# A change to a kernel

A Trainium2 kernel in raw Bass. Each change is traced through the code before it is run; then its result is given, and at the end why.

## The inputs

From the reference program:

~~~python
D_MODEL = 1024
BATCH = 1
SEQ = 512
DEPTH = 1
DEC_BATCH = 8
DEC_SEQ = 1
PAST_LEN = 4096
PAGE_SIZE = 128
MIX_WIDTH = D_MODEL
POOL_WIDTH = MIX_WIDTH // 2
POOL_GROUPS = 4
POOL_GROUP_DIM = POOL_WIDTH // POOL_GROUPS
POOL_WINDOWS = (2, 4, 8, 16)
POOL_BUF = max(POOL_WINDOWS) - 1
MLSTM_WIDTH = MIX_WIDTH - POOL_WIDTH
MLSTM_HEADS = 4
MLSTM_HEAD_DIM = MLSTM_WIDTH // MLSTM_HEADS
MLSTM_CHUNK = 64
N_MEM = 256
CA_HEADS = 4
CA_HEAD_DIM = D_MODEL // CA_HEADS
N_GROUPS = 4
EXPERTS_PER_GROUP = 4
N_EXPERTS = N_GROUPS * EXPERTS_PER_GROUP
TOP_K = 2
D_EXPERT = D_MODEL // 4
ALPHA = (2 * DEPTH) ** 0.25
BETA = (8 * DEPTH) ** -0.25
LN_EPS = 1e-5
GATE_OFF = POOL_WIDTH + 4 * MLSTM_WIDTH
IN_COLS = GATE_OFF + 2 * MLSTM_HEADS
kernel_name = "hymba_pool_mlstm_memxattn_hmoe_step"
F32 = jnp.float32
~~~

The reference program's inputs, by name, type and shape:

~~~text
x_prompt: float32 [1, 512, 1024]
x_sample: float32 [8, 1, 1024]
mem_prompt: float32 [1, 256, 1024]
cache_pool: float32 [1, 8, 15, 512]
state_mlstm_C: float32 [1, 8, 4, 128, 128]
state_mlstm_n: float32 [1, 8, 4, 128]
state_mlstm_m: float32 [1, 8, 4]
cache_mem_k: float32 [1, 8, 256, 4, 256]
cache_mem_v: float32 [1, 8, 256, 4, 256]
emb_ln_g: float32 [1024]
emb_ln_b: float32 [1024]
w_in: float32 [1, 1024, 2568]
b_i: float32 [1, 4]
b_f: float32 [1, 4]
pool_w: float32 [1, 4, 128, 128]
pool_scale: float32 [1, 512]
mlstm_norm_g: float32 [1, 512]
w_out: float32 [1, 1024, 1024]
ln1_g: float32 [1, 1024]
ln1_b: float32 [1, 1024]
ca_wq: float32 [1, 1024, 1024]
ca_wk: float32 [1, 1024, 1024]
ca_wv: float32 [1, 1024, 1024]
ca_wo: float32 [1, 1024, 1024]
ln2_g: float32 [1, 1024]
ln2_b: float32 [1, 1024]
w_gr: float32 [1, 1024, 4]
b_gr: float32 [1, 4]
w_er: float32 [1, 1024, 16]
b_er: float32 [1, 16]
w_gate: float32 [1, 16, 1024, 256]
w_up: float32 [1, 16, 1024, 256]
w_down: float32 [1, 16, 256, 1024]
ln3_g: float32 [1, 1024]
ln3_b: float32 [1, 1024]
~~~

## The kernel

This version passes the check below. Parts that the changes do not touch are left out, as marked.

~~~python
import numpy as np
import concourse.bass as bass
from concourse import mybir
from contextlib import ExitStack
F32 = mybir.dt.float32
BF16 = mybir.dt.bfloat16
U32 = mybir.dt.uint32
I32 = mybir.dt.int32
ALU = mybir.AluOpType
ACT = mybir.ActivationFunctionType
AX = mybir.AxisListType.X
D = 1024
NP_, NS = 512, 8
NTOK = NP_ + NS
TR = 128
# ... lines 16 to 18 left out
PROMPT = [0, 1, 2, 4]
NQT = len(PROMPT)
LAST_NORM = [3, 0, 1, 2, 4]
KC = D // 128
H, HD = 4, 128
# ... lines 24 to 70 left out
def constants():
# ... lines 72 to 89 left out
    for p in range(NFULL, NPASS):
        for n, lane, count, rank in PASS[p]:
            i = SORT0 + p - NFULL
            c[lane:lane + count, i] = LOADS[n]
            c[lane:lane + count, i + KCOL + NSORT] = (rank + np.arange(count)) * NE
# ... lines 95 to 102 left out
def layer_kernel(nc, a, o):
    (o_xp, o_xs, o_ppool, o_pC, o_pn, o_pm, o_pmk, o_pmv, o_spool, o_sC, o_sn, o_sm) = o
    ctx = ExitStack()
    with ctx:
        def sb(name, shape, dt=F32):
            return ctx.enter_context(nc.sbuf_tensor(name, shape, dt))
        def sem(name):
# ... lines 110 to 117 stand in the diff
        lst_d = dram("lst_d", [NE * R, LW], U32)
        y_d = dram("y_d", [2 * NTOK, D])
        lst_e = lst_d.rearrange("(r e) w -> r e w", e=NE)
        y_choice = y_d.rearrange("(c t) d -> c t d", c=2)
        xn = sb("xn", [128, NT, D])
        xT = sb("xT", [128, KC, NTOK])
        wring = sb("wring", [128, WR, KC, 512])
        con = sb("con", [128, COLS])
        gb = sb("gb", [128, 2, D])
        mkT = sb("mkT", [128, KC, NM])
        mv = sb("mv", [128, 2, D])
        poolw = sb("poolw", [128, 4, 128])
        wg = sb("wg", [128, 8 * KC + 24])
        wr = sb("wr", [128, 20 * KC + 12])
        smp = sb("smp", [128, 2560])
        colv = sb("colv", [128, 16])
        gcol = sb("gcol", [128, 32])
        wcol = sb("wcol", [128, NQT, H])
        st = sb("st", [128, 12])
        st_samples = sb("st_samples", [NS, 12])
        st_of = lambda t: st_samples if t == SAMPLES else st
        agg = sb("agg", [128, 2])
        rstd = sb("rstd", [128, NT])
        half = colv[:, 12:16]
        hst = sb("hst", [128, NT, 6])
        hagg = sb("hagg", [128, NT, 2])
        den = sb("den", [128, 2, NQT])
        P = sb("P", [128, 21038])
        sg8 = sb("sg8", [NS, 64])
        onesb = sb("onesb", [TR, TR], BF16)
        trib = sb("trib", [TR, TR], BF16)
        ps = [ctx.enter_context(nc.psum_tensor(f"ps{i}", [128, 512], F32)) for i in range(8)]
        RING_A, RING_D, MBANK = ps[0:3], ps[3:6], ps[6:8]
        ident = con[:, 0:128]
        invc = con[:, 256:320].rearrange("p (g c) -> p g c", g=4)
        def view(lo, n, pat=None, **kw):
            v = P[:, lo:lo + n]
            return v.rearrange(pat, **kw) if pat else v
# ... lines 156 to 159 left out
        sgT = view(6304, 2080, "p (h c) -> p h c", h=4)
        vn = view(8384, 2064, "p (t h c) -> p t h c", t=NQT, h=H)
        pst = view(10964, 1280)
# ... lines 163 to 174 stand in the diff
        mkn = view(16878 + 2048, 2048, "p (m d) -> p m d", m=2)
        parts = view(10964, NTOK)
        memT = view(2144, 2048, "p (k m) -> p k m", k=KC)
        WIDE = NTOK - 256
        quarter = lambda lo: view(lo, 1024, "p (k c) -> p k c", k=4)
        token_sum = lambda lo: view(lo, 4 * WIDE, "p (k c) -> p k c", k=4)
        wide = lambda lo: view(lo, WIDE)
        wsums = {"q": (11484, 12508, 13532), "k": (8384, 9408, 14556), "v": (11484, 12508, 13532),
                 "wq0": (4096, 5120, 15854), "wq1": (4096, 5120, 15854)}
        wsums = {name: [quarter(lo) for lo in los] for name, los in wsums.items()}
# ... lines 185 to 194 left out
        irow, frow, brow, mrow, trow, zrow = [P[0:4, 16878 + 520 * i:16878 + 520 * (i + 1)] for i in range(6)]
        masks_of = [smp[:, 0:512], gb[:, 0, 512:D], gb[:, 1, 512:D], view(16366, 512)]
        sums0 = masks_of[3]
        kw = gb[:, 0, 0:512].rearrange("p (t k) -> p t k", t=NQT)
        stateT, stateC, state_n = qT[:, :, 0:HD], qT[:, :, HD:2 * HD], qT[:, :, 2 * HD:2 * HD + 1]
# ... lines 200 to 218 left out
        late_samples = P[0:NS, NT * D:(NT + 1) * D]
# ... lines 220 to 230 left out
        qsn, ksn, vsn, n0 = [smp[0:NS, 512 * i:512 * (i + 1)] for i in range(1, 5)]
        qs2 = smp[0:NS, 0:D]
        ctxs = smp[:, 2048:2304]
        cross_rows = smp[0:NS, 1120:1120 + D]
# ... lines 235 to 243 stand in the diff
        Mb16 = sb("Mb16", [TR, NT, NE], BF16)
        dst = sb("dst", [TR, 2, NT], U32)
# ... lines 246 to 248 left out
        flag = sb("flag", [1, 1], I32)
        early_rows = smp[:, 2480:2480 + NFULL - 1].bitcast(U32)
        numbers = sb("numbers", [128, NT, 2], BF16)
# ... lines 252 to 258 left out
        eps = sb("eps", [128, 1])
        act_full, act_free, dve_full, dve_free = sem("act_full"), sem("act_free"), sem("dve_full"), sem("dve_free")
# ... lines 261 to 281 left out
        GATES_EXP, SCORES_EXP, CONTEXT_COPIED = 1, 2, 3
        CHOSEN, INDEXED, FLAGGED = 1, 2, 3
# ... lines 284 to 289 stand in the diff
        sq2_out, kq_done = sem("sq2_out"), sem("kq_done")
        qb_in = [sem(f"qb_in{i}") for i in range(4)]
# ... lines 292 to 321 left out
        BLOCKS = [("wk0", wcols(a["ca_wk"], 0)), ("wk1", wcols(a["ca_wk"], 512)),
# ... lines 323 to 329 left out
        BI = {name: i for i, (name, _) in enumerate(BLOCKS)}
# ... lines 331 to 362 left out
        def factors(name):
# ... lines 364 to 366 left out
            lo, hi = xT[:, 0:4, :], xT[:, 4:8, :]
# ... lines 368 to 382 left out
        def _(pe):
# ... lines 384 to 530 left out
            for k in range(KC):
                for h in range(H):
                    last = mm(bk[32 * h:32 * h + NS, 0:HD], xT[:, k, NP_:NTOK], w[:, k, h * HD:h * HD + HD], start=(k == 0), stop=(k == KC - 1))
            last.then_inc(act_full, 1)
            sample_values = na[0]
            at["sample values"] = sample_values
# ... lines 537 to 542 left out
            for t in range(NQT):
                nc.tensor.transpose(bk[:, 4 * t:4 * t + 4], irow[:, t * TR:t * TR + TR], ident[0:4, 0:4])
                nc.tensor.transpose(bk[:, 16 + 4 * t:20 + 4 * t], trow[:, t * TR:t * TR + TR], ident[0:4, 0:4])
            nc.tensor.transpose(bk[0:NS, 40:44], irow[:, NP_:NTOK], ident[0:4, 0:4])
            nc.tensor.transpose(bk[0:NS, 44:48], frow[:, NP_:NTOK], ident[0:4, 0:4]).then_inc(dve_full, 1)
            at["gcol"] = nd[0]
            for src in (qT, kT):
                bk = bank_d()
                for h in range(H):
                    last = nc.tensor.transpose(bk[0:NS, h * 128:h * 128 + 128], src[:, h, NP_:NTOK], ident)
# ... lines 553 to 560 stand in the diff
                offs.append(offs[-1] + NP_ - t * TR)
            def scores(h):
                for t in range(NQT):
# ... lines 564 to 567 left out
                for t in range(NQT):
                    last = nc.tensor.transpose(bk[:, t * 128:t * 128 + 128], kT[:, h, t * TR:t * TR + TR], ident)
                last.then_inc(dve_full, 1)
                at["keys", h] = nd[0]
            def numerators(h):
                for j in range(NQT):
                    pe.wait_ge(sel_done, NQT * h + j + 1)
                    bk = bank_a()
                    for i in range(j + 1):
                        c0 = offs[i] + (j - i) * TR
                        last = mm(bk[:, 0:HD + 1], pst[:, c0:c0 + TR], vn[:, i, h, :], start=(i == 0), stop=(i == j))
                    last.then_inc(act_full, 1)
                at["numerators", h] = na[0]
            def state(h):
                pe.wait_ge(dve_free, at["keys", h])
                bk = bank_a()
                for i in range(NQT):
# ... lines 585 to 587 left out
            def transpose_state(h):
                pe.wait_ge(act_free, at["state", h])
                nc.tensor.transpose(bank_a()[:, 0:HD], stateT[:, h, :], ident).then_inc(act_full, 1)
# ... lines 591 to 681 left out
            pe.wait_ge(cq_done, NS)
# ... lines 683 to 919 left out
            def turn_rows(p):
# ... lines 921 to 924 left out
                for q in range(2):
                    for j in range(4):
                        kk = 4 * q + j
# ... lines 928 to 999 left out
            with pe.If(over > 0):
                with pe.Fori(0, NE) as e:
                    pe.wait_ge(ov_w, e * 48 + 48)
                    for c in range(NCH):
                        n = e * NCH + c
                        pe.wait_ge(ov_x, n * 16 + 16)
                        for q in range(2):
                            for j in range(4):
                                kk = 4 * q + j
# ... lines 1009 to 1023 left out
        def _(sp):
            def block_load(i):
                if i >= WR:
                    sp.wait_ge(*used[i - WR])
                sp.dma_start(wring[:, i % WR], BLOCKS[i][1]).then_inc(blk_in[i % WR], 16)
# ... lines 1029 to 1047 left out
            block_load(1)
# ... lines 1049 to 1052 left out
            sp.dma_start(gb[:, 0, :], a["emb_ln_g"].partition_broadcast(128)).then_inc(emb_in, 16)
            sp.dma_start(gb[:, 1, :], a["emb_ln_b"].partition_broadcast(128)).then_inc(emb_in, 16)
            block_load(2)
            sp.dma_start(cache, a["cache_pool"][0].rearrange("b r c -> (b r) c")).then_inc(cache_in, 16)
            for i in range(3, BI["wc0"] + 1):
                block_load(i)
            sp.wait_ge(act_full, at["pool"])
            for i in range(2):
                sp.wait_ge(c_out[i], 64)
            for n in range(2):
# ... lines 1063 to 1072 stand in the diff
                kv_load(b - 1)
            kv_load(NS - 1)
            kv_load(NS)
# ... lines 1076 to 1112 left out
            with sp.If(over > 0):
                sp.wait_ge(x_out, 16)
                sp.wait_ge(half_out, 16)
                sp.wait_ge(rows_out, 16 * NQT)
# ... lines 1117 to 1121 left out
                with sp.Fori(0, NE) as e:
# ... lines 1123 to 1126 left out
                    for c in range(NCH):
# ... lines 1128 to 1131 left out
                        sp.dma_start(list1.bitcast(U32).unsqueeze(1), lst_e[c * C:c * C + C, bass.ds(e, 1), :]).then_inc(ov_idx, 16)
# ... lines 1133 to 1143 left out
                sp.wait_ge(x_out, 16 + 16 * NT)
            sp.wait_ge(x_out, 16)
            sp.wait_ge(half_out, 16)
# ... lines 1147 to 1153 stand in the diff
            sp.wait_ge(mv_out, 64)
            sp.wait_ge(un_out, 48)
            sp.wait_ge(sn_out, 16)
        @block.scalar
        def _(act):
# ... lines 1159 to 1166 left out
            def link(ins):
                steps[0] += 1
                ins.then_inc(act_step, 1)
                act.wait_ge(act_step, steps[0])
            act.dma_start(ident, a["consts"][:, 0:128]).then_inc(ident_in, 16)
            for m in range(2):
                bk = full()
                A(memT[:, 0:4, m * 128:m * 128 + 128], bk[:, :].rearrange("p (k c) -> p k c", k=4), ACT.Copy).then_inc(act_free, 1)
            act.dma_start(con[:, 128:COLS], a["consts"][:, 128:COLS]).then_inc(con_in, 16)
            def take_memory(name, hf, m):
                dstn = mkn if name == "k" else mv
                bk = full()
                A(dstn[:, m, hf * 512:hf * 512 + 512], bk[:, :], ACT.Copy).then_inc(act_free, 1)
# ... lines 1180 to 1182 left out
            def take_keys(m):
                for q in range(2):
                    bk = full()
                    A(mkT[:, 4 * q:4 * q + 4, m * 128:m * 128 + 128], bk[:, :].rearrange("p (k c) -> p k c", k=4), ACT.Copy).then_inc(act_free, 1)
            def take_x(t):
                n = rows_of(t)
                for q in range(2):
                    bk = full()
                    A(xT[:, 4 * q:4 * q + 4, START[t]:START[t] + n], bk[:, 0:4 * n].rearrange("p (k c) -> p k c", k=4), ACT.Copy).then_inc(act_free, 1)
# ... lines 1192 to 1204 left out
            for c0, cn in GRP:
                bk = full()
                A(parts[:, c0:c0 + cn], bk[:, 0:cn], ACT.Copy).then_inc(act_free, 1)
            def copy_first(name, scale, before=None):
                n = parts_width(name, 1)
                for i in range(2):
# ... lines 1211 to 1213 left out
                    A(u1[name][i][:, 0:n], part_bank(name, 1, i)[:, 0:n], ACT.Copy, scale=scale).then_inc(part_copied, 1)
# ... lines 1215 to 1227 left out
            A(trow[:, 0:NP_], trow[:, 0:NP_], ACT.Exp, scale=-1.0).then_inc(rows_act, 1)
# ... lines 1229 to 1236 left out
            def take_projection(dstn, cts, scale, groups=GRP, off=0):
                for ct in cts:
                    for c0, cn in groups:
                        bk = full()
                        A(dstn[:, ct, off + c0:off + c0 + cn], bk[:, 0:cn], ACT.Copy, scale=scale).then_inc(act_free, 1)
            def weights(h):
                act.wait_ge(mb_full, 16 * H)
                mb = masks_of[h]
                act.wait_ge(dve_free, at["gcol"])
                for t in range(NQT):
# ... lines 1247 to 1250 left out
            def take_numerators(h):
                if h >= 2:
                    act.wait_ge(dve_full, at["heads", h - 2])
                for j in range(NQT):
                    bk = full()
                    A(hn[:, h % 2, j, :], bk[:, 0:HD + 1], ACT.Copy).then_inc(act_free, 1)
            def take_state(h):
                bk = full()
                A(qT[:, h, 0:HD], bk[:, 0:HD], ACT.Copy)
                A(state_n[:, h, :], bk[:, HD:HD + 1], ACT.Copy).then_inc(act_free, 1)
# ... lines 1261 to 1266 stand in the diff
                        bk = full()
                        A(sgT[:, ct, c0:c0 + cn], bk[:, 0:cn], ACT.Exp, scale=-1.0).then_inc(act_free, 1)
            def finish_og(cts):
# ... lines 1270 to 1272 left out
                A(x, x, ACT.Exp, scale=-1.0).then_inc(sig_done, 1)
            weights(0)
            act.wait_ge(samples_dve, GATES_DIFFER)
            A(sg8[:, 12:20], sg8[:, 12:20], ACT.Exp)
            A(sg8[:, 20:24], sg8[:, 8:12], ACT.Exp, scale=-1.0).then_inc(samples_act, 1)
            take_og((0, 1))
# ... lines 1279 to 1301 stand in the diff
                    A(mixT[:, g, c0:c0 + cn], bk[:, 0:cn], ACT.Copy, scale=colv[:, g:g + 1]).then_inc(act_free, 1)
            def take_sample_rows(dstn):
                bk = full()
                for g in range(4):
                    last = A(dstn[:, 256 * g:256 * g + 256], bk[32 * g:32 * g + NS, 0:256], ACT.Copy)
# ... lines 1307 to 1317 left out
            for q in range(2):
                bk = full()
                A(qs2[:, q * 512:q * 512 + 512], bk[0:NS, :], ACT.Copy).then_inc(act_free, 1)
            def take_context(h, ec, group):
                c0, cn = group
                bk = full()
                A(ctxT[:, 2 * h + ec, c0:c0 + cn], bk[:, 0:cn], ACT.Copy).then_inc(act_free, 1)
            def scale_probs(n):
                act.wait_ge(inv_done, n + 1)
# ... lines 1327 to 1333 stand in the diff
                A(Er[:, n % 4, :], bk[:, 0:NM], ACT.Exp, bias=mx4[:, n % 4:n % 4 + 1], accum_out=mx4[:, 4 + n % 4:5 + n % 4]).then_inc(act_free, 1)
                if n >= 1:
# ... lines 1336 to 1343 left out
            A(Es, RING_D[(at["sample scores"] - 1) % 3][0:32, 0:NM], ACT.Exp, bias=mx4[0:32, 0:1], accum_out=mx4[0:32, 4:5]).then_inc(samples_act, 1)
# ... lines 1345 to 1350 left out
            def route_exp(n):
                r = rt[0:rows_of(n), n, :]
                act.wait_ge(rt_dve, 2 * n + 1)
                A(r[:, 20:24], r[:, 20:24], ACT.Exp, accum_out=r[:, 92:93]).then_inc(rt_act, 1)
# ... lines 1355 to 1363 left out
            def turn_x(t):
                n = rows_of(t)
                act.wait_ge(x2_ready, t + 1)
                A(xturn[0:n, t], xn[0:n, t, :].rearrange("p (q k) -> p k q", k=KC), ACT.Copy).then_inc(x2_turned, 1)
# ... lines 1368 to 1379 left out
            A(ctxs, MBANK[0][:, 0:CE], ACT.Copy).then_inc(samples_act, 1)
# ... lines 1381 to 1401 left out
            def expert_in(p):
                act.wait_ge(xgT_full, 2 * p + 1)
                A(xgT[:, p % 3, 0:4, :], ps[0][:, :].rearrange("p (k c) -> p k c", k=4), ACT.Copy).then_inc(xgT_act, 1)
            def expert_exp(p):
# ... lines 1406 to 1408 left out
                A(sgm, GU[p % 2][:, 0:DE], ACT.Exp, scale=-1.0).then_inc(sgm_ready, 1)
            def expert_hidden(p):
                act.wait_ge(hT_full, p + 1)
                A(hT[:, p % 2], HT[p % 2][:, 0:2 * C].rearrange("p (f c) -> p f c", f=2), ACT.Copy).then_inc(hT_ready, 1)
            def expert_out(p):
# ... lines 1414 to 1417 left out
                A(ysb[:, p % 3, 0:512], ps[4][:, :], ACT.Copy, scale=entry(p)[:, 1:2]).then_inc(y_act, 1)
            act.wait_ge(x2_out, 16 * NT)
            for q in range(2):
                act.wait_ge(xgT_full, q + 1)
                A(xgT[:, 0, 4 * q:4 * q + 4, :], ps[6 + q][:, :].rearrange("p (k c) -> p k c", k=4), ACT.Copy).then_inc(xgT_act, 1)
            for p in range(NPASS):
# ... lines 1424 to 1427 left out
                if p == 0:
                    expert_in(1)
                    for t in range(NT):
                        n = rows_of(t)
                        A(xn[0:n, t, :], xn[0:n, t, :], ACT.Copy, scale=ALPHA).then_inc(xa_ready, 1)
# ... lines 1433 to 1445 left out
            for i, t in enumerate(LAST_NORM):
# ... lines 1447 to 1449 left out
                A(squares[0:n, :], xn[0:n, t, :], ACT.Square, bias=mean3[0:n, t:t + 1], accum_out=square3[0:n, t:t + 1]).then_inc(x3_square, 1)
                act.wait_ge(x3_square, i + 2)
                A(r, square3[0:n, t:t + 1], ACT.Sqrt, scale=1.0 / D, bias=eps[0:n, :]).then_inc(x3_root, 1)
                if i < NT - 1:
                    act.wait_ge(x3_rstd, i + 1)
                    act.wait_ge(x3_centred, i + 1)
                    A(centred3[0:n, t, :], centred3[0:n, t, :], ACT.Copy, scale=r).then_inc(x3_scaled, 1)
# ... lines 1457 to 1459 left out
            with act.If(over > 0):
                act.wait_ge(y_full, NPASS)
                with act.Fori(0, NE * NCH) as n:
                    act.wait_ge(ov_pe, n * 4 + MULTIPLIED)
                    A(sgm, GU[0][:, 0:DE], ACT.Exp, scale=-1.0).then_inc(ov_sg, 1)
                act.wait_ge(x_in, 80 + 16 * NT)
                for t in range(NT):
                    n = rows_of(t)
                    turned = centred3[0:n, t, :].rearrange("p (k q) -> p k q", k=KC)
                    A(xn[0:n, t, :].rearrange("p (q k) -> p k q", k=KC), turned, ACT.Copy, scale=ALPHA).then_inc(xa_ready, 1)
                for i, t in enumerate(LAST_NORM):
                    n = rows_of(t)
                    act.wait_ge(x3_mean, NT + i + 1)
                    A(squares[0:n, :], xn[0:n, t, :], ACT.Square, bias=mean3[0:n, t:t + 1], accum_out=square3[0:n, t:t + 1]).then_inc(x3_square, 1)
                    act.wait_ge(x3_square, NT + i + 2)
                    A(rstd[0:n, t:t + 1], square3[0:n, t:t + 1], ACT.Sqrt, scale=1.0 / D, bias=eps[0:n, :]).then_inc(x3_root, 1)
        @block.vector
        def _(dve):
# ... lines 1478 to 1485 left out
            def link(ins):
                steps[0] += 1
                ins.then_inc(dve_step, 1)
                dve.wait_ge(dve_step, steps[0])
# ... lines 1490 to 1518 left out
            def sum_weights(name, n, after=None):
# ... lines 1520 to 1524 left out
                if n == 1:
                    dve.wait_ge(blk_in[BI[name] % WR], 16 * (BI[name] // WR + 1))
# ... lines 1527 to 1535 left out
            def sum_tokens(name, cols, done, last):
                lo, hi = xT[:, 0:4, :], xT[:, 4:8, :]
# ... lines 1538 to 1547 left out
            def add_part(name, p, i, dst, part, scale):
# ... lines 1549 to 1552 left out
                V.scalar_tensor_tensor(dst, src, scale, part, ALU.mult, ALU.add).then_inc(part_added, 1)
# ... lines 1554 to 1623 left out
            dve.wait_ge(act_full, at["sample values"])
# ... lines 1625 to 1630 left out
            V.tensor_copy(sg8[:, 0:8], bk[0:NS, 40:48]).then_inc(dve_free, 1)
            bk = full()
            V.tensor_copy(qsn, bk[0:NS, :]).then_inc(dve_free, 1)
# ... lines 1634 to 1640 stand in the diff
            link(V.tensor_tensor(sg8[:, 8:12], sg8[:, 24:28], sg8[:, 0:4], ALU.max))
            link(V.tensor_tensor(sg8[:, 12:16], sg8[:, 0:4], sg8[:, 8:12], ALU.subtract))
            V.tensor_tensor(sg8[:, 16:20], sg8[:, 24:28], sg8[:, 8:12], ALU.subtract).then_inc(samples_dve, 1)
            offs = [0]
            for t in range(NQT):
                offs.append(offs[-1] + NP_ - t * TR)
            def products(h):
                for t in range(NQT):
                    bk = full()
                    dve.wait_ge(wexp_done, NQT * h + t + 1)
# ... lines 1651 to 1653 left out
                for t in range(NQT):
# ... lines 1655 to 1659 left out
            v4 = lambda x: x.rearrange("p (h c) -> p h c", h=H)
            b4 = lambda x: x.unsqueeze(2).broadcast_to([NS, H, HD])
            pr = P[0:NS, 14830:14830 + 512]
            link(V.tensor_tensor(pr, qsn, ksn, ALU.mult))
            link(V.tensor_reduce(sg8[:, 32:36], v4(pr), AX, ALU.add))
# ... lines 1665 to 1674 left out
            V.tensor_tensor(n0, n0, ksn, ALU.add).then_inc(samples_dve, 1)
            link(V.tensor_tensor(v4(vsn), v4(vsn), b4(sg8[:, 32:36]), ALU.mult))
            def head_norm1(h):
# ... lines 1678 to 1685 left out
                V.tensor_tensor(x[:, :, 0:HD], x[:, :, 0:HD], d0.unsqueeze(2).broadcast_to([128, NQT, HD]), ALU.mult).then_inc(scaled_done, 1)
            def head_statistics(h):
                x = hn[:, h % 2]
                dve.wait_ge(scaled_done, h + 1)
                for t in range(NQT):
                    last = V.bn_stats(hst[:, t, :], x[:, t, 0:HD])
                link(last)
                for t in range(NQT):
                    last = V.bn_aggr(hagg[:, t, :], hst[:, t, :])
                last.then_inc(hs_var, 1)
            def head_norm2(h):
                dve.wait_ge(hs_rstd, h + 1)
                dve.wait_ge(hs_var, h + 1)
                for t in range(NQT):
                    x = hn[:, h % 2, t, 0:HD]
                    last = V.scalar_tensor_tensor(x, x, hagg[:, t, 0:1], den[:, 1, t:t + 1].broadcast_to([128, HD]), ALU.subtract, ALU.mult)
                last.then_inc(hn_ready, 1)
            def take_heads(h):
                bk = full()
# ... lines 1705 to 1714 stand in the diff
                V.tensor_copy(un[0:NPOOL + NS, 256 * i:256 * i + 256], bk[0:NPOOL + NS, 0:256]).then_inc(dve_free, 1)
            def pool_diff(g):
# ... lines 1717 to 1729 left out
                V.scalar_tensor_tensor(us, csum[:, g, :], 1.0 / w, us, ALU.mult, ALU.subtract).then_inc(dif_done, 1)
            head_norm1(0)
# ... lines 1732 to 1756 stand in the diff
            pool_diff(0)
# ... lines 1758 to 1764 stand in the diff
                n = rows_of(t)
                V.tensor_copy(rt[0:n, t, 0:20], bk[0:n, 0:20]).then_inc(dve_free, 1)
# ... lines 1767 to 1778 left out
            def residual_samples(rows, signal):
                dve.wait_ge(act_free, at[rows])
                x = xn[0:NS, SAMPLES, :]
                link(V.scalar_tensor_tensor(x, x, ALPHA, mixed_rows if rows == "mixed rows" else cross_rows, ALU.mult, ALU.add))
# ... lines 1783 to 1794 stand in the diff
                last = V.bn_stats(hst[0:NS, h, :], vsn[:, h * HD:h * HD + HD])
            link(last)
            for h in range(H):
                last = V.bn_aggr(hagg[0:NS, h, :], hst[0:NS, h, :])
            last.then_inc(hs_var, 1)
            dve.wait_ge(hs_rstd, H + 1)
            dve.wait_ge(hs_var, H + 1)
            for h in range(H):
                x = vsn[:, h * HD:h * HD + HD]
# ... lines 1804 to 1807 left out
            for h in range(H):
                last = V.scalar_tensor_tensor(mixT[:, 4 + h, NP_:NTOK], bk[:, h * NS:h * NS + NS], colv[:, 4 + h:5 + h], sgT[:, h, NP_:NTOK], ALU.mult, ALU.mult)
            last.then_inc(dve_free, 1)
            residual(4, x1_ready, between=[lambda n=n: sum_weights("wq0", n) for n in (1, 2, 3)])
# ... lines 1812 to 1818 stand in the diff
            sum_tokens("wq0", (256, WIDE), TOKENS["wq0"] + 4, False)
            add_parts("wq1", 2, qcT[:, 4:8, :], CE ** -0.5)
# ... lines 1821 to 1829 left out
            NQ = NQT * 4
# ... lines 1831 to 2106 left out
            for i, t in enumerate(LAST_NORM):
# ... lines 2108 to 2111 left out
                for q in range(2):
                    lo, hi = q * 512, q * 512 + 512
# ... lines 2114 to 2120 left out
                    V.tensor_tensor_reduce(out=x[:, lo:hi], in0=x[:, lo:hi], in1=total_q, scale=1.0, scalar=0.0,
                                           op0=ALU.add, op1=ALU.add, accum_out=part3[0:n, t, q:q + 1]).then_inc(row_parts, 1)
# ... lines 2123 to 2128 left out
                if i == NT - 1:
# ... lines 2130 to 2132 left out
                    for lo, hi in ((0, 512), (512, D)):
                        V.scalar_tensor_tensor(centred[:, lo:hi], centred[:, lo:hi], r, gb[0:n, 1, lo:hi], ALU.mult, ALU.add).then_inc(last_ready, 1)
# ... lines 2135 to 2170 left out
        def _(pool):
            G = nc.gpsimd
            steps = [0]
            def link(ins):
                steps[0] += 1
                ins.then_inc(pool_step, 1)
                pool.wait_ge(pool_step, steps[0])
# ... lines 2178 to 2192 left out
            pool.dma_start(sg8[:, 28:32], a["state_mlstm_m"][0]).then_inc(st_in, 16)
            pows = [0]
            def norm_rstd(t):
# ... lines 2196 to 2200 left out
                G.tensor_tensor(x, x, half[0:n, 0:1], ALU.pow).then_inc(rstd_ready, 1)
# ... lines 2202 to 2211 left out
            G.memset(tokz[:, :, :, 1:2], 0.0)
            for w in (0, 2):
                G.iota(tokz[:, :, :, w].bitcast(I32), pattern=[[0, R // 128], [0, NE]], base=NOROW, channel_multiplier=0).then_inc(memset_done, 1)
            pool.wait_ge(memset_done, 2)
            pool.dma_start(lst_d.rearrange("(p r) w -> p (r w)", p=128), tokz.bitcast(U32).rearrange("p j e w -> p (j e w)")).then_inc(lst_zero, 16)
            def masks(h):
                offs = [0]
                for t in range(NQT):
                    offs.append(offs[-1] + NP_ - t * TR)
                for t in range(NQT):
                    pool.wait_ge(dve_free, at["scores", h, t])
                    blk = pst[:, offs[t]:offs[t] + TR]
                    G.affine_select(blk, blk, pattern=[[1, TR]], compare_op=ALU.is_ge, fill=0.0, base=0, channel_multiplier=-1).then_inc(sel_done, 1)
            def head_rstd(h, n, m):
                pool.wait_ge(hs_var, h + 1)
                link(G.tensor_scalar(den[0:n, 1, 0:m], hagg[0:n, 0:m, 1:2].rearrange("p t c -> p (t c)"), LN_EPS, None, ALU.add))
                G.tensor_tensor(den[0:n, 1, 0:m], den[0:n, 1, 0:m], half[0:n, 0:m], ALU.pow).then_inc(hs_rstd, 1)
            def state_out(h):
# ... lines 2230 to 2251 stand in the diff
            link(G.memset(zeros, 0.0))
            pool.wait_ge(blk_in[BI["v"] % WR], 16 * (BI["v"] // WR + 1))
            zero_rows = y_d.rearrange("(p r) (c k) -> p (r c) k", p=104, k=256)
            pool.dma_start(zero_rows, zeros[0:104].unsqueeze(1).broadcast_to(list(zero_rows.shape))).then_inc(zero_out, 16)
            pool.dma_start(o_xp[0, 0:(NQT - 1) * TR, :], a["ln3_b"][0].partition_broadcast((NQT - 1) * TR)).then_inc(beta_out, 16)
            pool.dma_start(o_xs.rearrange("b one d -> (b one) d"), a["ln3_b"][0].partition_broadcast(NS)).then_inc(beta_out, 16)
# ... lines 2258 to 2262 left out
            for h in range(H):
                pool.dma_start(masks_of[h], mask_d[h].partition_broadcast(128)).then_inc(mb_full, 16)
            pool.wait_ge(*used[BI["k"]])
            G.memset(vn[:, :, :, HD:HD + 1], 1.0).then_inc(memset_done, 1)
            pool.wait_ge(*used[BI["v"]])
            G.memset(uT[:, :, 0:PADC], 0.0).then_inc(memset_done, 1)
# ... lines 2269 to 2316 stand in the diff
                norm_rstd(t)
            pool.wait_ge(x1_ready, NT)
# ... lines 2319 to 2326 stand in the diff
                x = kvr[:, b % 3]
                G.tensor_tensor(x, x, qb[:, b % 4:b % 4 + 1].broadcast_to([128, 2, D]), ALU.mult).then_inc(kq_done, 1)
            pool.wait_ge(sq2_out, 16)
            pool.wait_ge(dve_free, at["probs", 4 * NQT - 1])
            G.memset(paz, 0.0).then_inc(tok_ready, 1)
            for w, second in ((0, 0), (2, NTOK)):
                G.iota(tokg[:, 0:SAMPLES, :, w].bitcast(I32), pattern=[[TR, SAMPLES], [second, 2]], base=0, channel_multiplier=1).then_inc(tok_ready, 1)
                for t in (SAMPLES, 4):
                    G.iota(tokg[:, t, :, w].bitcast(I32), pattern=[[second, 2]], base=START[t], channel_multiplier=1).then_inc(tok_ready, 1)
# ... lines 2336 to 2406 left out
            with pool.If(over > 0):
# ... lines 2408 to 2410 left out
                def step(i, done):
                    G.tensor_tensor(turn[:, i:i + 1], turn[:, 3:4], turn[:, 3:4], ALU.mult).then_inc(done, 1)
# ... lines 2413 to 2442 left out
~~~

## The check

Each version is built for the chip and then run in the instruction-level simulator with its race detector on. The run must end, and the outputs must be finite and agree with the reference within bounds. A version can fail by a data race, a semaphore race, a deadlock, NaN or inf, wrong values, a read of memory that it has not written, or a refusal by the build. The simulator fills memory that was never written with NaN and refuses most reads of bytes that still belong to an earlier tile.

## Change 1, to the kernel above

~~~diff
--- before.py
+++ after.py
@@ -110,8 +110,8 @@
             return ctx.enter_context(nc.semaphore(name))
         def dram(name, shape, dt=F32):
             return nc.dram_tensor(name, shape, dt, kind="Internal").ap()
-        qk_d = dram("qk_d", [NS, 1024])
-        swc_d = dram("swc_d", [NS, H])
+        qk_d = dram("qk_d", [NS, H, 2 * HD])
+        swc_d = dram("swc_d", [H, NS])
         sq2_d = dram("sq2_d", [NS, D])
         x2_d = dram("x2_d", [NTOK, D])
         mask_d = dram("mask_d", [H, NP_])
@@ -163,12 +163,11 @@
         pp = view(12484, 1056, "p (b c) -> p b c", b=2)
         hn = view(13540, 1032, "p (b t c) -> p b t c", b=2, t=NQT)
         mixed_rows = P[0:NS, 13540:13540 + D]
-        BUF = (1, 0, 1, 0, 0, 1, 1, 1)
-        earlier = lambda b: BUF[:b].count(BUF[b])
-        Cs = [view(lo, 512, "p (h k) -> p h k", h=H) for lo in (16878, 14830)]
-        qk_b = [view(lo + 512, 1024) for lo in (16878, 14830)]
-        Cq_b = [x[:, 0:512].rearrange("p (h k) -> p h k", h=H) for x in qk_b]
-        Ck_b = [x[:, 512:1024].rearrange("p (h k) -> p h k", h=H) for x in qk_b]
+        PAIR = lambda b: b // 2 % 2
+        Cs = [view(lo, 512, "p (j k) -> p j k", j=4) for lo in (14830, 15598, 16878, 17646)]
+        q_rows, k_rows = [[view(lo + 512 + 128 * i, 128).unsqueeze(1) for lo in (14830, 15598, 16878, 17646)] for i in range(2)]
+        qk_rows = [view(lo + 512, 256) for lo in (14830, 15598, 16878, 17646)]
+        kv_outer, cq_products = view(10450, 512, "p (j k) -> p j k", j=4), view(18438, 512, "p (j k) -> p j k", j=4)
         tokz = view(15854, LW * NE * R // 128, "p (j e w) -> p j e w", e=NE, w=LW)
         mixT = view(16878, 4160, "p (k c) -> p k c", k=KC)
         memn = view(16878, 2048, "p (m d) -> p m d", m=2)
@@ -235,9 +234,9 @@
         Es = poolw[0:32, 0:2, :].rearrange("p a b -> p (a b)")
         sS = poolw[:, 2, 0:64].rearrange("p (m r) -> p m r", m=2)
         csum = sb("csum", [128, 4, NS])
-        cq = sb("cq", [128, H, NS])
-        vsT = sb("vsT", [128, H, NS])
-        wcb = sb("wcb", [128, NS, H])
+        cq = sb("cq", [128, 4, NS])
+        vsT = sb("vsT", [128, 4, NS])
+        wcb = sb("wcb", [128, NS])
         mx4 = sb("mx4", [128, 12])
         rt = smp[0:TR, 0:NT * 100].rearrange("p (t c) -> p t c", t=NT)
         lgT = smp[:, 512:512 + 2 * TR].rearrange("p (b c) -> p b c", b=2)
@@ -284,6 +283,7 @@
         usum_done, dif_done = sem("usum_done"), sem("dif_done")
         bounce, cq_done, cupd_done = sem("bounce"), sem("cq_done"), sem("cupd_done")
         c_in = [sem(f"c_in{i}") for i in range(2)]
+        c_scaled = sem("c_scaled")
         c_store = [sem(f"c_store{i}") for i in range(2)]
         scaled_done = sem("scaled_done")
         hs_var, hs_rstd = sem("hs_var"), sem("hs_rstd")
@@ -553,8 +553,8 @@
                 last.then_inc(dve_full, 1)
             pe.wait_ge(act_free, sample_values)
             bk = bank_d()
-            for h in range(H):
-                last = nc.tensor.transpose(bk[:, h * NS:h * NS + NS], vsn[:, h * 128:h * 128 + 128], ident[0:NS, 0:NS])
+            for j in range(4):
+                last = nc.tensor.transpose(bk[:, j * NS:j * NS + NS], vsn.rearrange("b (p j) -> b j p", j=4)[:, j, :], ident[0:NS, 0:NS])
             last.then_inc(dve_full, 1)
             offs = [0]
             for t in range(NQT):
@@ -1063,10 +1063,10 @@
                 kv_load(n)
             sp.wait_ge(part_full, made["wq1", 3, 1] + 1)
             kv_load(2)
-            block_load(BI["wc1"])
             sp.wait_ge(sq2_out, 16)
             for b in range(4):
                 sp.dma_start(qb[:, b % 4], sq2_d[b].partition_broadcast(128)).then_inc(qb_in[b % 4], 16)
+            block_load(BI["wc1"])
             for b in range(4, NS):
                 sp.wait_ge(kq_done, b - 3)
                 sp.dma_start(qb[:, b % 4], sq2_d[b].partition_broadcast(128)).then_inc(qb_in[b % 4], 16)
@@ -1147,7 +1147,7 @@
             sp.wait_ge(rows_out, 16 * NQT)
             sp.wait_ge(out_done, 16 * 2)
             for i in range(2):
-                sp.wait_ge(c_store[i], 16 * BUF.count(i))
+                sp.wait_ge(c_store[i], 64)
             for i in range(2):
                 sp.wait_ge(c_out[i], 64)
             sp.wait_ge(mk_out, 64)
@@ -1261,6 +1261,10 @@
             def take_turned_state(h):
                 bk = full()
                 A(stateC[:, h, :], bk[:, 0:HD], ACT.Copy).then_inc(act_free, 1)
+            def scale_state(b):
+                act.wait_ge(bounce, 64)
+                act.wait_ge(c_in[PAIR(b)], 64 * (b // 4 + 1))
+                A(Cs[b % 4], Cs[b % 4], ACT.Copy, scale=wcb[:, b:b + 1]).then_inc(c_scaled, 1)
             def take_og(cts):
                 for ct in cts:
                     for c0, cn in GRP:
@@ -1279,23 +1283,31 @@
             take_numerators(0)
             take_state(0)
             weights(1)
+            scale_state(0)
+            scale_state(1)
             finish_og((0, 1))
+            scale_state(2)
+            scale_state(3)
             take_og((2, 3))
             take_turned_state(0)
             take_numerators(1)
             take_state(1)
             weights(2)
+            scale_state(4)
+            scale_state(5)
             finish_og((2, 3))
             take_projection(uT, (2, 3), 1.0, off=PADC)
             take_turned_state(1)
             take_numerators(2)
             take_state(2)
             weights(3)
+            scale_state(6)
+            scale_state(7)
             take_projection(uT, (0, 1), 1.0, off=PADC)
             take_turned_state(2)
             take_numerators(3)
             take_state(3)
-            act.wait_ge(c_store[0], 16 * BUF.count(0))
+            act.wait_ge(c_store[1], 64)
             for g in (2, 3, 1, 0):
                 for c0, cn in GRP:
                     bk = full()
@@ -1327,7 +1339,7 @@
                 s = n % 4
                 A(Er[:, s, :], Er[:, s, :], ACT.Copy, scale=mx4[:, 8 + s:9 + s]).then_inc(prob_ready, 1)
             NQ = NQT * 4
-            act.wait_ge(c_store[1], 16 * BUF.count(1))
+            act.wait_ge(c_store[0], 64)
             for n in range(NQ):
                 bk = full()
                 act.wait_ge(nmax_done, n + 1)
@@ -1634,7 +1646,7 @@
             bk = full()
             V.tensor_copy(ksn, bk[0:NS, :]).then_inc(dve_free, 1)
             bk = full()
-            V.tensor_copy(vsT[:, :, :], bk[:, 0:H * NS].rearrange("p (h b) -> p h b", h=H)).then_inc(dve_free, 1)
+            V.tensor_copy(vsT[:, :, :], bk[:, 0:4 * NS].rearrange("p (j b) -> p j b", j=4)).then_inc(dve_free, 1)
             dve.wait_ge(dve_free, nf[0])
             dve.wait_ge(st_in, 32)
             link(V.tensor_tensor(sg8[:, 24:28], sg8[:, 4:8], sg8[:, 28:32], ALU.add))
@@ -1705,10 +1717,12 @@
                 dve.wait_ge(sig_done, h // 2 + 1)
                 V.scalar_tensor_tensor(mixT[:, 4 + h, 0:NP_], bk[:, :], colv[:, 4 + h:5 + h], sgT[:, h, 0:NP_], ALU.mult, ALU.mult).then_inc(dve_free, 1)
             def carried(b):
-                dve.wait_ge(c_in[BUF[b]], 32 * (earlier(b) + 1))
-                for h in range(H):
-                    last = V.tensor_tensor_reduce(out=Cq_b[BUF[b]][:, h, :], in0=Cs[BUF[b]][:, h, :], in1=Cq_b[BUF[b]][:, h, :], scale=1.0, scalar=0.0,
-                                                  op0=ALU.mult, op1=ALU.add, accum_out=cq[:, h, b:b + 1])
+                dve.wait_ge(c_scaled, b + 1)
+                if b > 0:
+                    dve.wait_ge(cq_done, b)
+                for j in range(4):
+                    last = V.tensor_tensor_reduce(out=cq_products[:, j, :], in0=Cs[b % 4][:, j, :], in1=q_rows[b % 4][:, 0, :], scale=1.0, scalar=0.0,
+                                                  op0=ALU.mult, op1=ALU.add, accum_out=cq[:, j, b:b + 1])
                 last.then_inc(cq_done, 1)
             def take_last(i):
                 bk = full()
@@ -1732,25 +1746,27 @@
             products(1)
             head_statistics(0)
             carried(0)
+            head_norm2(0)
             carried(1)
-            head_norm2(0)
+            carried(2)
+            carried(3)
             take_heads(0)
             head_norm1(1)
             products(2)
             head_statistics(1)
-            carried(2)
-            carried(3)
+            carried(4)
             head_norm2(1)
+            carried(5)
             take_heads(1)
             take_last(1)
             head_norm1(2)
             products(3)
             head_statistics(2)
+            carried(6)
             head_norm2(2)
+            carried(7)
             pool_diff(2)
-            carried(4)
             pool_diff(3)
-            carried(5)
             take_heads(2)
             take_last(0)
             pool_diff(1)
@@ -1758,7 +1774,6 @@
             head_norm1(3)
             head_statistics(3)
             head_norm2(3)
-            carried(6)
             take_heads(3)
             def take_logits(t):
                 bk = full()
@@ -1783,12 +1798,10 @@
                 norm(SAMPLES, signal)
             dve.wait_ge(gb_in, 32)
             residual(0, x1_ready)
-            carried(7)
             residual(1, x1_ready)
             bk = full()
-            ck = P[0:NS, 10964:10964 + 512]
-            link(V.tensor_tensor(v4(ck), v4(bk[0:NS, :]), b4(sg8[:, 16:20]), ALU.mult))
-            V.tensor_tensor(vsn, vsn, ck, ALU.add).then_inc(dve_free, 1)
+            values = vsn.rearrange("b (p j) -> b p j", j=4)
+            V.tensor_tensor(values, values, bk[0:NS, :].rearrange("b (j p) -> b p j", j=4), ALU.add).then_inc(dve_free, 1)
             dve.wait_ge(dve_free, nf[0])
             link(V.tensor_tensor(v4(vsn), v4(vsn), b4(sg8[:, 40:44]), ALU.mult))
             for h in range(H):
@@ -1812,7 +1825,7 @@
             residual_samples("mixed rows", x1_ready)
             add_parts("wq0", 2, qcT[:, 0:4, :], CE ** -0.5)
             dve.wait_ge(act_free, at["x1 prompt"])
-            dve.wait_ge(c_store[1], 16 * BUF.count(1))
+            dve.wait_ge(c_store[0], 64)
             sum_tokens("wq0", (0, 256), TOKENS["wq0"], True)
             sum_weights("wq0", 4)
             dve.wait_ge(act_free, at["x1 turned"])
@@ -2230,22 +2243,20 @@
                 pool.wait_ge(act_free, at["turned state", h])
                 pool.dma_start(o_pC[0, 0, h], stateC[:, h, :]).then_inc(c_out[h % 2], 16)
                 pool.dma_start(o_pn[0, 0, h].rearrange("(k one) -> k one", one=1), state_n[:, h, :]).then_inc(c_out[h % 2], 16)
-            def load_state(b):
-                i = BUF[b]
-                if earlier(b) > 0:
-                    pool.wait_ge(c_store[i], 16 * earlier(b))
-                pool.dma_start(Cs[i], a["state_mlstm_C"][0, b].rearrange("h v k -> v h k")).then_inc(c_in[i], 16)
-                pool.dma_start(qk_b[i], qk_d[b].partition_broadcast(128)).then_inc(c_in[i], 16)
+            def load_states(b):
+                if b >= 4:
+                    pool.wait_ge(c_store[PAIR(b)], 32)
+                for i in (b, b + 1):
+                    pool.dma_start(Cs[i % 4].rearrange("p j k -> p (j k)"), a["state_mlstm_C"][0, i].rearrange("h (o j) k -> (h o) (j k)", j=4)).then_inc(c_in[PAIR(i)], 16)
+                    pool.dma_start(qk_rows[i % 4], qk_d[i].unsqueeze(1).broadcast_to([H, 32, 2 * HD])).then_inc(c_in[PAIR(i)], 16)
             def update_state(b):
                 pool.wait_ge(cq_done, b + 1)
-                wv = wcb[:, b, :].unsqueeze(2).broadcast_to([128, H, HD])
-                vv = vsT[:, :, b:b + 1].broadcast_to([128, H, HD])
-                c, k = Cs[BUF[b]], Ck_b[BUF[b]]
-                G.tensor_tensor(c, c, wv, ALU.mult)
-                link(G.tensor_tensor(k, k, vv, ALU.mult))
-                G.tensor_tensor(c, c, k, ALU.add).then_inc(cupd_done, 1)
+                c = Cs[b % 4]
+                kk = k_rows[b % 4].broadcast_to([128, 4, HD])
+                link(G.tensor_tensor(kv_outer, kk, vsT[:, :, b:b + 1].broadcast_to([128, 4, HD]), ALU.mult))
+                G.tensor_tensor(c, c, kv_outer, ALU.add).then_inc(cupd_done, 1)
                 pool.wait_ge(cupd_done, b + 1)
-                pool.dma_start(o_sC[0, b].rearrange("h v k -> v h k"), c).then_inc(c_store[BUF[b]], 16)
+                pool.dma_start(o_sC[0, b].rearrange("h (o j) k -> (h o) (j k)", j=4), c.rearrange("p j k -> p (j k)")).then_inc(c_store[PAIR(b)], 16)
             def window_sums():
                 pool.wait_ge(act_free, at["u", 0])
                 G.tensor_tensor(sums0, uT[:, 0, PADC:PADC + NP_], uT[:, 0, PADC - 1:PADC + NP_ - 1], ALU.add).then_inc(usum_done, 1)
@@ -2269,48 +2280,48 @@
             G.memset(pp[:, :, 0:PADC], 0.0).then_inc(memset_done, 1)
             masks(0)
             pool.wait_ge(samples_dve, STATE_READY)
-            pool.dma_start(qk_d[:, 0:512], qsn).then_inc(bounce, 16)
-            pool.dma_start(qk_d[:, 512:1024], ksn).then_inc(bounce, 16)
-            pool.dma_start(swc_d, sg8[:, 16:20]).then_inc(bounce, 16)
+            pool.dma_start(qk_d[:, :, 0:HD], qsn.rearrange("b (h k) -> b h k", h=H)).then_inc(bounce, 16)
+            pool.dma_start(qk_d[:, :, HD:2 * HD], ksn.rearrange("b (h k) -> b h k", h=H)).then_inc(bounce, 16)
+            pool.dma_start(swc_d.rearrange("h b -> b h"), sg8[:, 16:20], allow_slow_non_contiguous=True).then_inc(bounce, 16)
             pool.dma_start(o_sn[0].rearrange("b h k -> b (h k)"), n0).then_inc(sn_out, 16)
             pool.dma_start(o_sm[0], sg8[:, 8:12]).then_inc(out_done, 16)
             pool.wait_ge(bounce, 48)
-            pool.dma_start(wcb[:, :, :].rearrange("p b h -> p (b h)"), swc_d.rearrange("b h -> (b h)").partition_broadcast(128)).then_inc(bounce, 16)
+            pool.dma_start(wcb[:, :], swc_d.unsqueeze(1).broadcast_to([H, 32, NS])).then_inc(bounce, 16)
             pool.wait_ge(bounce, 64)
             pool.wait_ge(lst_zero, 16)
             pool.wait_ge(zero_out, 16)
-            load_state(0)
-            load_state(1)
+            load_states(0)
+            load_states(2)
             head_rstd(0, TR, NQT)
             masks(1)
-            for h in (0, 1):
-                update_state(2 * h)
-                update_state(2 * h + 1)
-                load_state(2 * h + 2)
-                load_state(2 * h + 3)
-                head_rstd(h + 1, TR, NQT)
-                masks(h + 2)
-                state_out(h)
+            for b in range(4):
+                update_state(b)
+            load_states(4)
+            load_states(6)
+            head_rstd(1, TR, NQT)
+            masks(2)
+            state_out(0)
+            update_state(4)
+            update_state(5)
+            head_rstd(2, TR, NQT)
+            masks(3)
+            state_out(1)
+            update_state(6)
+            update_state(7)
             def norm_vectors(gname, bname):
                 pool.dma_start(gb[:, 0, :], a[gname][0].partition_broadcast(128)).then_inc(gb_in, 16)
                 pool.dma_start(gb[:, 1, :], a[bname][0].partition_broadcast(128)).then_inc(gb_in, 16)
-            update_state(4)
-            update_state(5)
             window_sums()
             pool.wait_ge(act_full, at["state", 3])
             norm_vectors("ln1_g", "ln1_b")
-            load_state(6)
             state_out(2)
             head_rstd(3, TR, NQT)
-            update_state(6)
-            load_state(7)
             pool.wait_ge(dve_free, at["last u", 0])
             pool.dma_start(o_ppool[0, 0], un[0:NPOOL, :]).then_inc(un_out, 16)
             pool.dma_start(o_spool[0, :, NPOOL - 1, :], un[NPOOL:NPOOL + NS, :]).then_inc(un_out, 16)
             pool.dma_start(o_spool[0, :, 0:NPOOL - 1, :], a["cache_pool"][0, :, 1:NPOOL, :]).then_inc(un_out, 16)
             norm_rstd(0)
             state_out(3)
-            update_state(7)
             norm_rstd(1)
             head_rstd(4, NS, H)
             for t in (2, 4, SAMPLES):
@@ -2319,8 +2330,8 @@
             norm_vectors("ln2_g", "ln2_b")
             pool.wait_ge(act_free, at["sample q"])
             pool.wait_ge(sn_out, 16)
+            pool.dma_start(sq2_d, qs2).then_inc(sq2_out, 16)
             pool.dma_start(sortc, a["consts"][:, SORT0:SORT0 + SORTC]).then_inc(sortc_in, 16)
-            pool.dma_start(sq2_d, qs2).then_inc(sq2_out, 16)
             for b in range(NS):
                 pool.wait_ge(kv_in[b % 3], 16 * (b // 3 + 1))
                 pool.wait_ge(qb_in[b % 4], 16 * (b // 4 + 1))
~~~

### Trace

1. Hunks in order.
- `qk_d` becomes [8,4,256] and `swc_d` becomes [4,8].
- Two state buffers become four slots of 768 columns. `kv_outer` is added at 10450 and `cq_products` at 18438, and `PAIR` replaces `BUF`.
- `cq`, `vsT` and `wcb` are re-indexed, and the semaphore `c_scaled` is added.
- PE: the value transposes take a stride of 4.
- SP: `block_load(BI["wc1"])` moves behind four qb loads, and the closing `c_store` waits become 64.
- ACT: `scale_state` is added and its calls placed; the two `c_store` waits swap index.
- DVE: `vsT` copy, `carried`, its placement, the `values` sum, one `c_store` wait.
- Pool: `load_states`, `update_state`, the bounce DMAs, the order of calls, and `sq2_d` before `sortc`.

2. State layout. The load is `rearrange("h (o j) k -> (h o) (j k)", j=4)`. The h stride is 16384 and the o stride is 512; 32·512 = 16384, so (h o) merges into 128 rows of 512 contiguous words. Partition p = 32h+o, slot j, holds row v = 4o+j. The store uses the same map.

3. Do the values match it? A flat value index is 128h+4o+j = 4p+j. `vsn.rearrange("b (p j) -> b j p", j=4)[:, j, :]` gives [8,128], and its transpose gives [128,8] at columns 8j. `vsT[p,j,b]` is therefore v of row 4o+j of head h. The outer product takes k_rows, which must be head h's key on partitions 32h to 32h+31. `qk_d[i].unsqueeze(1).broadcast_to([H, 32, 2 * HD])` walks h, then 32 copies, then 256 words, which is that. The match holds.

4. The gate. `swc_d.rearrange("h b -> b h")` receives sg8[8,4], so `swc_d[h,b]` is the weight. The broadcast gives `wcb[32h+o,b]`, and `scale=wcb[:, b:b+1]` is a legal [128,1] pointer scalar. Is the weight applied twice or lost? Formerly `ck` multiplied C·q by sg8[:,16:20] and Pool multiplied C by the weight. Now C is scaled before both uses and both multiplications are gone. Once each, as needed.

5. Return of cq. The PE lines after `pe.wait_ge(cq_done, NS)` are left out. `cq` keeps its shape [128,4,8], so block j of the bank is cq[:, j, :] transposed if they stay as four transposes. `bk[0:NS, :].rearrange("b (j p) -> b p j", j=4)` then meets vsn's 4p+j. Only one operand is in PSUM, and the output is fp32 in SBUF. The later multiplication is held by `dve.wait_ge(dve_free, nf[0])`.

6. DMA shapes. The destination `qk_rows` is [128,256] and its source [4,32,256]; both count 32768 elements. `wcb` is [128,8] against [4,32,8], 1024 each. The SBUF side keeps partitions in dim 0, which the Trainium skill's DMA page requires; the extra dim is in DRAM, and a repeated source is allowed. Whether the builder accepts unequal ranks is not shown, nor is its handling of the flag on the transposed `swc_d` store. Some risk of a refusal stays.

7. Space. Slots are 14830..15598, 15598..16366, 16878..17646 and 17646..18414; together exactly the two old ranges, clear of `masks_of[3]` at 16366..16878. `kv_outer` is 10450..10962: vn ends at 8384+2064 = 10448 and pst starts at 10964. Other views in that gap could sit in left-out lines; none printed does. `un`'s address is left out.

8. `cq_products` is 18438..18950. This is mrow on partitions 0 to 3 and mixT[:,3] (16878+1560 = 18438, to 18958). For mixT: ACT writes g=3 after `act.wait_ge(c_store[1], 64)`. The fourth increment comes from b=7's store, behind `cq_done` 8, so every product write is over. For mrow: its readers are left out. The first product write follows `c_scaled` 1, behind weights(1) and `mb_full` 64, so any mask_d source has been read. An output DMA from mrow would not necessarily be covered by that; none is printed.

9. Semaphore counts. load_states(0) issues four DMAs on c_in[0], total 64; scale 0 and 1 wait for 64. load_states(2) does likewise on c_in[1]. load_states(4) waits for c_store[0] ≥ 32, both stores of b=0,1 and no others, then brings c_in[0] to 128; `64 * (4 // 4 + 1)` = 128. load_states(6) waits for c_store[1] ≥ 32, then c_in[1] reaches 128. Can a later group's increments meet an earlier wait? Group 4 is issued only after update 1, hence after scale 1 passed its wait; group 6 likewise after scale 3. Final c_store values are 64 each.

10. Slot hazards. ACT scales C after the DMA; DVE waits for `c_scaled` b+1; Pool waits for `cq_done` b+1 before writing C. Pool's wait for `cupd_done` precedes the store, and the store's full count precedes the reload. k_rows is read inside a `link`. kv_outer is rewritten only after cupd_done. q_rows is read by DVE before cq_done. `dve.wait_ge(cq_done, b)` orders successive product writes, and the four j slices are disjoint. Later users of 14830..16366 wait for c_store[0], which now names those slots; mixT's lower part waits for c_store[1], its own slots.

11. Cycle through ACT, DVE and Pool, first trip. Loads 0 and 2 are issued before head_rstd(0). ACT passes weights(1), and scales 0 and 1. DVE passes products(1) and head_statistics(0), then carried(0). Pool meets hs_var 1, then masks(1) with its products done, then update 0. head_norm2(0) needs hs_rstd 1, which Pool has given. carried(2) needs ACT past finish_og((0,1)), whose wait is left out but which follows take_og((0,1)).

12. Middle trip. Pool's loads 4 and 6 need carried(0..3), all before take_heads(0). head_norm1(1) needs numerators(1), which need masks(1), issued before the updates. products(2) needs weights(2), before scale_state(4). head_statistics(1) precedes carried(4), so head_rstd(1) and masks(2) run. state_out(0) needs turned state 0, copied earlier on ACT. carried(4) and (5) then release updates 4 and 5.

13. Last trip. numerators(2) need masks(2), already run. products(3) follows weights(3), head_statistics(2) releases head_rstd(2), and masks(3) follows products(3). Scales 6 and 7 come before ACT's wait for c_store[1]. state_out(1) needs turned state 1, before weights(3). carried(6) and (7) release updates 6 and 7, and only then window_sums. That needs u 0, which ACT produces after scale_state(7) without waiting for the stores. No cycle appears.

14. SP and sq2. `sq2_out` depends on "sample q", not on wc1, the second half of a later output weight. Postponing that load adds no printed cycle; it still precedes the b ≥ 4 waits on kq_done. sq2_d before sortc swaps two independent DMAs behind the same waits.

15. Weighing. Arithmetic, counts and slot reuse close. The riskiest new access is `cq_products` over mixT[:,3], closed by `act.wait_ge(c_store[1], 64)`. What remains is unseen: a late reader of mrow, another tenant of 10450..10962, and acceptance of unequal DMA ranks. The forecast is a pass.

Verdict before the run: it passes the check (chance of passing: 75 in 100).

### Result

The version passed the check. It also gave the right result on a Trainium2 chip.

## Why change 1 passed

A near version failed with a data race:

~~~text
RaceCondition: Single-core race (core 0)
WRITE(P) without proper synchronization with prior op WRITE(P) which is DVE instruction #151, but this WRITE is only synchronized with DVE instructions through #146.
Prior Instruction I-4415 : DVE TENSOR_TENSOR_REDUCE wait:S[c_scaled]>=1 out=[dt.float32@P_set+12244:[[21038, 128], [1, 128]], dt.float32@cq_set:[[32, 128], [1, 1]]] in=[dt.float32@P_set+14830:[[21038, 128], [1, 128]], dt.float32@P_set+15342:[[21038, 128], [1, 128]], 0, 1] isa_opcode=174 verify=True op_name=TENSOR_TENSOR_REDUCE rd1_en=True subdim=0 shape=CustomDveShape.TTSS imm2=0.0 row=1 perf_max=0 stateful=False 
[cut]
~~~

From that version to this one:

~~~diff
--- before.py
+++ after.py
@@ -168,5 +168,5 @@
         q_rows, k_rows = [[view(lo + 512 + 128 * i, 128).unsqueeze(1) for lo in (14830, 15598, 16878, 17646)] for i in range(2)]
         qk_rows = [view(lo + 512, 256) for lo in (14830, 15598, 16878, 17646)]
-        kv_outer, cq_scratch = view(10450, 512, "p (j k) -> p j k", j=4), view(12244, 128)
+        kv_outer, cq_products = view(10450, 512, "p (j k) -> p j k", j=4), view(18438, 512, "p (j k) -> p j k", j=4)
         tokz = view(15854, LW * NE * R // 128, "p (j e w) -> p j e w", e=NE, w=LW)
         mixT = view(16878, 4160, "p (k c) -> p k c", k=KC)
@@ -1719,6 +1719,8 @@
             def carried(b):
                 dve.wait_ge(c_scaled, b + 1)
+                if b > 0:
+                    dve.wait_ge(cq_done, b)
                 for j in range(4):
-                    last = V.tensor_tensor_reduce(out=cq_scratch, in0=Cs[b % 4][:, j, :], in1=q_rows[b % 4][:, 0, :], scale=1.0, scalar=0.0,
+                    last = V.tensor_tensor_reduce(out=cq_products[:, j, :], in0=Cs[b % 4][:, j, :], in1=q_rows[b % 4][:, 0, :], scale=1.0, scalar=0.0,
                                                   op0=ALU.mult, op1=ALU.add, accum_out=cq[:, j, b:b + 1])
                 last.then_inc(cq_done, 1)
~~~

The easiest place to break is the throwaway product output of `carried`. Each call runs four `tensor_tensor_reduce` instructions with no wait between them, and only the last increments `cq_done`. Here they write `cq_products[:, j, :]`, four disjoint blocks of 128 columns. From one call to the next, `dve.wait_ge(cq_done, b)` orders reuse of those blocks.

The near version sent all of them to `cq_scratch`, `view(12244, 128)`. The prior instruction, I-4415 (DVE #151), writes P+12244 and `cq` at offset 0 with input P+14830: that is b=0, j=0. The later write is cut from the message; it is likely the j=1 reduce, whose knowledge of DVE reaches only #146. In-order issue did not count as ordering for two writes of the same bytes.

That rule comes from the message. The Trainium skill's VectorE page says the DRAIN is no data-visibility fence and measures same-engine read-after-write; it does not settle write-after-write. Whether the near version harms a chip: not run; no printed line reads the scratch. The blocks without the `cq_done` wait: not run.

Before change 1 the output was `Cq_b[BUF[b]][:, h, :]`, a separate slice per h, and a buffer's reuse followed `c_store` and `c_in`.

The trace in hindsight. The forecast was right. Step 10 decided it: `dve.wait_ge(cq_done, b)` and "the four j slices are disjoint" are exactly what the near version lacks. Step 15 named another access as riskiest, the later reuse as mixT[:,3].

Step 8 is incomplete: 18438..18950 also overlaps memn (16878..18926) and 24 columns of mkn (from 18926); their last reads lie in left-out lines. Recounted, c_store[1] gets stores 2, 3, 6 and 7, so 64.

The pass settles for the checker the DMA ranks and the transposed store (step 6), tenants of 10450..10962 (step 7) and mrow readers (step 8). The chip result was right too. Steps 5, 7, 8 and 11 rested partly on left-out lines; step 14 guessed at wc1's use.

To carry over. When a change redirects the discarded elementwise output of several back-to-back VectorE reduces, check that each has its own bytes, or that a wait or an explicit drain orders every reuse, within one call and between calls.
